# A change to a kernel

A Trainium2 kernel in Tile. Each change is traced through the code before it is run; then its result is given, and at the end why.

## The inputs

From the reference program:

~~~python
D_MODEL = 2048
BATCH = 1
SEQ = 256
DEPTH = 1
CHUNK = 64
GDN_HEAD_DIM = 128
GDN_WIDTH = D_MODEL // 2
GDN_HEADS = GDN_WIDTH // GDN_HEAD_DIM
SC_WIDTH = D_MODEL - GDN_WIDTH
GDN_CONV = 4
SC_CONV = 3
FFN_CONV = 3
N_MEM = 256
XATTN_HEADS = 4
XATTN_HEAD_DIM = D_MODEL // XATTN_HEADS
D_FF = ((8 * D_MODEL // 3 + 255) // 256) * 256
N_MIX_IN = 4 * GDN_WIDTH + 2 * GDN_HEADS + 3 * SC_WIDTH
EPS = 1e-6
Q_BLOCK = 128
HEAD_WIDTH = 128
MLA_HEADS = (D_MODEL // 2) // HEAD_WIDTH
MLA_NOPE_DIM = 128
MLA_ROPE_DIM = 64
MLA_V_DIM = 128
MLA_QK_DIM = MLA_NOPE_DIM + MLA_ROPE_DIM
MLA_Q_RANK = 768
MLA_KV_RANK = 512
MLA_WIDTH = MLA_HEADS * MLA_V_DIM
FOX_HEADS = (D_MODEL // 2) // HEAD_WIDTH
FOX_HEAD_DIM = HEAD_WIDTH
FOX_WIDTH = FOX_HEADS * FOX_HEAD_DIM
D_MIX = MLA_WIDTH + FOX_WIDTH
ROPE_THETA = 10000.0
NORM_EPS = 1e-6
IN_SPLITS = (MLA_Q_RANK, MLA_KV_RANK, MLA_ROPE_DIM, MLA_WIDTH,
             FOX_WIDTH, FOX_WIDTH, FOX_WIDTH, FOX_HEADS, FOX_WIDTH)
def setup_inputs(seed=0):
    out = dict(first_inputs(seed))
    for name, value in second_inputs(seed + 1).items():
        if name != "x":
            out[name + "_2"] = value
    return out
def setup_inputs(seed=0):
    import zlib
    import numpy as np
    out = dict(_drawn_inputs(seed))
    spreads = {}
    factors = {'gdn_out_norm': 7.736,
     'xattn_norm': 8.0,
     'mem_norm': 8.0,
     'ffn_norm': 4.529,
     'g_q_latent_2': 8.0,
     'g_kv_latent_2': 6.037,
     'g_post_2': 30.931,
     'b_forget_2': 64.0}
    for name, (base, spread) in spreads.items():
        noise = np.random.default_rng([zlib.crc32(name.encode()), seed]).standard_normal(out[name].shape)
        drawn = base * np.exp(spread * noise) if base else spread * noise
        out[name] = __import__('jax').numpy.asarray(drawn.astype(out[name].dtype))
    for name, factor in factors.items():
        out[name] = (out[name] * factor).astype(out[name].dtype)
    return out
~~~

## The kernel

This version passes the check below. Parts that the changes do not touch are left out, as marked.

~~~python
import math
from contextlib import ExitStack
import numpy as np
import concourse.bass as bass
import concourse.tile as tile
from concourse import mybir
F32 = mybir.dt.float32
F32R = mybir.dt.float32r
I32 = mybir.dt.int32
AF = mybir.ActivationFunctionType
ALU = mybir.AluOpType
AX = mybir.AxisListType
PSUM = bass.MemoryType.PSUM
MUL, ADD, SUB, MAXI, MINI = ALU.mult, ALU.add, ALU.subtract, ALU.max, ALU.min
P = 128
TOK = 256
D = 2048
KD = D // P
EPS = 1e-6
DFF = 5632
NFF = DFF // P
BIG = 1.0e30
_C = {}
_n = 0
for _name, _w in (
    ("mix", 16), ("xat", 16), ("memn", 16), ("ffn", 16), ("fin", 16), ("pre", 16),
    ("gconv", 96), ("sconv", 24), ("fconv", 264), ("gout", 1), ("gq", 6), ("gkv", 4),
    ("alog", 8), ("dtb", 8), ("bf", 8), ("invf", 1), ("sign", 1), ("hpi", 1),
):
    _C[_name] = (_n, _w)
    _n += _w
NCOL = _n
LEVELS = (16, 32, 64)
NMAT = 4 + len(LEVELS) + 2
MEM_AT = 100
WARM = 5
SECTIONS = ((0, 16), (16, 32), (32, 44))
class Ev:
    def __init__(self):
        self.ok = False
class XT(Ev):
    def __init__(self, b=None):
        super().__init__()
        if b is not None:
            self.make(b)
    def make(self, b):
        self.t = b.S("x", dt=F32R)
        self.hi = self.t[:, 0:TOK]
        self.lo = self.t[:, TOK : 2 * TOK]
class Job(list):
    def __init__(self):
        super().__init__()
        self.st = {"joined": False}
    def join(self):
        self.st["joined"] = len(self) == 2
        return self
class Half:
    def __init__(self, b, n):
        self.b, self.sl, self.ok = b, {}, [False] * n
    def __getitem__(self, i):
        if i // 2 not in self.sl:
            self.sl[i // 2] = self.b.S("hf")
        return self.sl[i // 2][:, (i % 2) * TOK : (i % 2 + 1) * TOK]
    def slab(self, j):
        self[2 * j]
        return self.sl[j]
def fl(ap):
    return ap.bitcast(F32)
def r3(ap, n):
    return ap.rearrange("p (a b) -> p a b", a=n)
def bc(col, n):
    return col.unsqueeze(2).to_broadcast([P, col.shape[1], n])
def bcm(mat, n):
    return mat.unsqueeze(1).to_broadcast([P, n, mat.shape[1]])
def block_rows(d):
    return bass.AP(tensor=d.tensor, offset=0, ap=[[P, P], [P * P + P, 4], [1, P]])
def block_diag(d):
    return bass.AP(tensor=d.tensor, offset=0, ap=[[16 * P + 16, 32], [P, 16], [1, 16]])
class Builder:
    LOOK_HI = 3
    LOOK_LO = 2
    NRAW = 8
    def __init__(self, ctx, tc, A):
        self.tc, self.nc, self.A = tc, tc.nc, A
        nc = self.nc
        self.V, self.AC, self.G, self.T = nc.vector, nc.scalar, nc.gpsimd, nc.tensor
        self.cp = ctx.enter_context(tc.tile_pool(name="cp", bufs=1))
        self.wp = ctx.enter_context(tc.tile_pool(name="wp", bufs=1))
        self.sp = ctx.enter_context(tc.tile_pool(name="sp", bufs=1))
        self.mp = ctx.enter_context(tc.tile_pool(name="mp", bufs=4, space=PSUM))
        self.dp = ctx.enter_context(tc.tile_pool(name="dp", bufs=1, space=bass.MemoryType.DRAM))
        self.qp = ctx.enter_context(tc.tile_pool(name="qp", bufs=4, space=PSUM))
        self.n = 0
        self.gens, self.fresh, self.posts = [], [], []
        self.psfree, self.mmlive = 4, 0
    def _t(self, pool, w, tag, bufs, nm, dt):
        self.n += 1
        return pool.tile([P, w], dt, tag=tag, bufs=bufs, name=f"{nm}{self.n}")
    def S(self, nm, dt=F32):
        return self._t(self.sp, 512, "s", 55, nm, dt)
    def H(self, nm):
        return self._t(self.sp, TOK, "h", 18, nm, F32)
    def Cc(self, nm):
        return self._t(self.sp, 16, "c", 40, nm, F32)
    def ps(self):
        assert self.psfree > 0
        self.psfree -= 1
        return self._t(self.qp, 512, "q", 4, "ps", F32)
    def psdone(self, n=1):
        self.psfree += n
    def pre(self):
        while not self.pres:
            yield
        return self.pres.pop(0)
    def col(self, name, i=0, n=1):
        o = _C[name][0] + i
        return self.cst[:, o : o + n]
    def add(self, gen):
        self.fresh.append(gen)
    def step(self):
        for g in list(self.gens):
            try:
                next(g)
            except StopIteration:
                self.gens.remove(g)
        self.gens += self.fresh
        self.fresh = []
    def need(self, ev):
        n = 0
        while not ev.ok:
            self.run_posts()
            self.step()
            n += 1
            assert n < 300, "work that never gets ready"
    def run_posts(self):
        while self.posts and all(e.ok for e in self.posts[0][0]):
            _, g = self.posts.pop(0)
            try:
                next(g)
                self.fresh.append(g)
            except StopIteration:
                pass
    def unit(self, src, F, mm, post=None):
        return (src, F, mm, post)
    def mmbank(self):
        n = 0
        while self.mmlive >= 4:
            self.run_posts()
            if self.mmlive >= 4:
                self.step()
            n += 1
            assert n < 300, "no bank gets free"
        self.mmlive += 1
        return self._t(self.mp, 512, "m", 4, "mm", F32)
    def rel(self):
        self.mmlive -= 1
    def highs(self, ps, hi, j0, xs, k0, n, first):
        for j in range(n):
            x = xs[k0 + j]
            self.need(x)
            self.T.matmul(ps, hi[:, (j0 + j) * P : (j0 + j + 1) * P], x.t, start=first and j == 0, stop=False)
    def lows(self, ps, lo, j0, xs, k0, n):
        for j in range(n):
            self.T.matmul(ps[:, 0:TOK], lo[:, (j0 + j) * P : (j0 + j + 1) * P], xs[k0 + j].hi,
                          start=False, stop=False)
    def blocks(self, ps, hi, lo, j0, xs, k0, n, first, last, held=()):
        m = n - 1 if last else n
        self.highs(ps, hi, j0, xs, k0, m, first)
        if last:
            self.need(xs[k0 + m])
        for h in held:
            self.lows(ps, *h)
        self.lows(ps, lo, j0, xs, k0, n)
        if last:
            self.T.matmul(ps, hi[:, (j0 + m) * P : (j0 + m + 1) * P], xs[k0 + m].t, start=first and m == 0, stop=True)
    def merge(self, ps, out):
        t = self.H("mg")
        self.AC.copy(t, ps[:, TOK:])
        yield
        self.V.tensor_tensor(out, ps[:, 0:TOK], t, ADD)
        self.rel()
    def times(self, ps, out, R):
        t = self.H("ms")
        yield from self.merge(ps, t)
        while not R.ok:
            yield
        dst = out
        if not isinstance(out, bass.AP):
            dst = yield from out
        self.V.tensor_tensor(dst, t, R.b, MUL)
        return dst
    def scaled_pre(self, ps, R):
        pre = []
        def get():
            pre.append((yield from self.pre()))
            return pre[0][:, 4:]
        yield from self.times(ps, get(), R)
        return pre[0]
    def jobB(self, w, ui, parts, xs, post, srcs=None):
        units, k0 = Job(), 0
        st = units.st
        K = sum(parts)
        for i, nk in enumerate(parts):
            def mm(hi, lo, k0=k0, nk=nk):
                if k0 == 0:
                    st["ps"] = self.mmbank()
                    if st["joined"]:
                        self.highs(st["ps"], hi, 0, xs, 0, nk, True)
                        st["held"] = [(lo, 0, xs, 0, nk)]
                        return
                self.blocks(st["ps"], hi, lo, 0, xs, k0, nk, k0 == 0, k0 + nk == K, st.pop("held", ()))
            last = i == len(parts) - 1
            pf = (lambda: [((), post(st["ps"]))]) if last else None
            src = self.A[w][ui + i] if srcs is None else srcs[i]
            units.append(self.unit(src, nk * P, mm, pf))
            k0 += nk
        return units
    def jobB_pair(self, w, ui, nk, xs, posts):
        st = {}
        def mm(hi, lo):
            for n in range(2):
                st[n] = self.mmbank()
                self.blocks(st[n], hi, lo, n * nk, xs, 0, nk, True, True)
        pf = lambda: [((), posts[n](st[n])) for n in range(2)]
        return [self.unit(self.A[w][ui], 2 * nk * P, mm, pf)]
    def jobA(self, w, ui, K, xs, post, ready=(), early=None):
        st, units, held = {}, [], []
        n = K // 2
        def half(hi, lo, i, t):
            for j in range(2):
                k = 2 * i + j
                x = xs[k]
                self.need(x)
                c, s, ps = slice(j * 512, (j + 1) * 512), slice(t * P, (t + 1) * P), st["ps"][t]
                self.T.matmul(ps, x.hi[:, s], hi[:, c], start=k == 0, stop=False)
                self.T.matmul(ps, x.hi[:, s], lo[:, c], start=False, stop=False)
                self.T.matmul(ps, x.lo[:, s], hi[:, c], start=False, stop=k == K - 1)
        for i in range(n):
            def mm(hi, lo, i=i):
                if i == 0:
                    st["ps"] = [self.mmbank(), self.mmbank()]
                half(hi, lo, i, 0)
                held.append((hi, lo, i))
                if early and n - 1 > i >= n - self.LOOK_LO - 2:
                    return
                if early and i == n - 1:
                    for _ in early(st["ps"][0]):
                        pass
                while held:
                    half(*held.pop(0), 1)
            last = i == n - 1
            pf = (lambda: [(ready, post(st["ps"]))]) if last else None
            units.append(self.unit(self.A[w][ui + i], 1024, mm, pf))
        return units
    @staticmethod
    def skew(jobs, m):
        out = []
        for i in range(max(len(j) for j in jobs[:m])):
            for j in jobs[:m]:
                if i < len(j):
                    out.append(j[i])
        for j in jobs[m:]:
            out += j.join()
        return out
    def load(self, i):
        if i < len(self.units):
            src, F = self.units[i][:2]
            r = self._t(self.wp, 1024, "raw", self.NRAW, "raw", F32)
            self.nc.sync.dma_start(r[:, 0:F], src[:, 0:F])
            self.raw[i] = r
    def split_hi(self, i):
        if i < len(self.units):
            F = self.units[i][1]
            hi = self._t(self.wp, 1024, "whi", self.LOOK_HI + 1, "whi", F32R)
            self.AC.copy(hi[:, 0:F], self.raw[i][:, 0:F])
            self.whi[i] = hi
    def split_lo(self, i):
        if i < len(self.units):
            F = self.units[i][1]
            lo = self._t(self.wp, 1024, "wlo", self.LOOK_LO + 2, "wlo", F32R)
            self.V.tensor_tensor(lo[:, 0:F], self.raw.pop(i)[:, 0:F], fl(self.whi[i][:, 0:F]), SUB)
            self.wlo[i] = lo
            self.load(i + self.NRAW)
    def stream(self, units, hooks):
        for i in range(len(self.whi), self.LOOK_HI):
            self.split_hi(i)
        for i in range(len(self.wlo), self.LOOK_LO):
            self.split_lo(i)
        for i, u in enumerate(units):
            self.split_hi(i + self.LOOK_HI)
            self.split_lo(i + self.LOOK_LO)
            for h in hooks.get(id(u), ()):
                h()
            u[2](self.whi.pop(i), self.wlo.pop(i))
            if u[3] is not None:
                self.posts += u[3]()
            self.run_posts()
            self.step()
        while self.posts or self.gens or self.fresh:
            self.run_posts()
            self.step()
    def split(self, src, x, s=slice(0, TOK)):
        self.AC.copy(x.hi[:, s], src)
        self.V.tensor_tensor(x.lo[:, s], src, fl(x.hi[:, s]), SUB)
    def rsq(self, v, w):
        y, q = self.Cc("ry")[:, 0:w], self.Cc("rq")[:, 0:w]
        self.AC.activation(y, v, AF.Sqrt)
        yield
        self.V.reciprocal(y, y)
        self.V.tensor_tensor(q, y, y, MUL)
        self.V.scalar_tensor_tensor(q, q, -0.5, v, MUL, MUL)
        self.V.scalar_tensor_tensor(y, q, 1.5, y, ADD, MUL)
        return y
    def split_tile(self, src):
        hi, lo = self.S("th", dt=F32R), self.S("tl", dt=F32R)
        self.AC.copy(hi, src)
        self.V.tensor_tensor(lo, src, fl(hi), SUB)
        return hi, lo
    def mm3(self, ps, a, b, first, last):
        self.T.matmul(ps, a[0], b[0], start=first, stop=False)
        self.T.matmul(ps, a[0], b[1], start=False, stop=False)
        self.T.matmul(ps, a[1], b[0], start=False, stop=last)
    def sums(self, accs):
        yield
        while self.psfree < 1:
            yield
        ps = self.ps()
        for i, a in enumerate(accs):
            a = a if isinstance(a, list) else [a]
            for t in range(2):
                for j, b in enumerate(a):
                    self.T.matmul(ps[:, 2 * i + t : 2 * i + t + 1], b[:, t * P : (t + 1) * P],
                                  self.ones[:, 0:1], start=j == 0, stop=j == len(a) - 1)
        return ps
    def spread(self, cols, n):
        w = self.S("dg")
        for i in range(n):
            self.V.tensor_scalar(w[:, i * P : (i + 1) * P], self.ones, cols[:, i : i + 1], None, MUL)
        yield
        yield
        while self.psfree < 1:
            yield
        ps = self.ps()
        for i in range(n):
            self.T.transpose(ps[:, i * P : (i + 1) * P], w[:, i * P : (i + 1) * P], self.ident)
        return ps
    def g_rms(self, R, acc, width):
        ps = yield from self.sums([acc])
        yield
        v = self.Cc("v")[:, 0:2]
        self.V.tensor_scalar(v, ps[:, 0:2], 1.0 / width, EPS, MUL, ADD)
        self.psdone()
        R.c = yield from self.rsq(v, 2)
        ps = yield from self.spread(R.c, 2)
        yield
        R.b = self.H("rb")
        self.AC.copy(R.b, ps[:, 0:TOK])
        self.psdone()
        R.ok = True
    def prep(self, src, gain, x, acc, first):
        self.AC.activation(x.hi, src, AF.Identity, scale=gain)
        if first:
            self.AC.activation(acc, src, AF.Square)
        else:
            sq = self.H("sq")
            self.AC.activation(sq, src, AF.Square)
            self.G.tensor_tensor(acc, acc, sq, ADD)
        yield
        self.V.scalar_tensor_tensor(x.lo, src, gain, fl(x.hi), MUL, SUB)
        x.ok = True
    def conv(self, pre, taps, K):
        t = self.H("cv")
        o = 4 - (K - 1)
        yield
        self.AC.activation(t, pre[:, o : o + TOK], AF.Identity, scale=taps[:, 0:1])
        yield
        for j in range(1, K):
            self.V.scalar_tensor_tensor(t, pre[:, o + j : o + j + TOK], taps[:, j : j + 1], t, MUL, ADD)
        self.pres.append(pre)
        return t
    def constants(self):
        nc, A = self.nc, self.A
        self.cst = self.cp.tile([P, NCOL], F32, name="cst")
        self.mats = self.cp.tile([P, NMAT * P], F32, name="mats")
        self.neg = self.cp.tile([P, 3 * P], F32, name="neg")
        self.mixg = self.cp.tile([P, KD], F32, name="mixg")
        nc.scalar.dma_start(self.mixg, A["cst"][:, 0:KD])
        m = lambda i: self.mats[:, i * P : (i + 1) * P]
        self.ident, self.ones, self.upper, self.causal = m(0), m(1), m(2), m(3)
        self.lev = [m(4 + i) for i in range(len(LEVELS))]
        self.eye16 = self.mats[:, (NMAT - 2) * P :]
        self.pres = [self.cp.tile([P, 4 + TOK], F32, name=f"pre{i}") for i in range(4)]
        for p in self.pres:
            self.G.memset(p[:, 0:4], 0.0)
    def late_constants(self):
        self.nc.sync.dma_start(self.mats, self.A["mats"])
        self.nc.sync.dma_start(self.cst, self.A["cst"])
    def bias(self):
        for i in (0, 2):
            self.G.tensor_copy(self.neg[:, i * P : (i + 1) * P], self.causal)
        self.G.memset(self.neg[:, P : 2 * P], 0.0)
    def first_x(self):
        nc = self.nc
        self.xs = [XT(self) for _ in range(KD)]
        raws = [self.S("xr") for _ in range(8)]
        def get(j, q):
            q.dma_start(raws[j], self.A["xT"][:, j * 512 : (j + 1) * 512])
        get(0, nc.sync)
        get(1, nc.scalar)
        self.load(0)
        get(3, nc.scalar)
        get(2, nc.sync)
        warm = self.Cc("warm")
        self.V.memset(warm, 0.0)
        self.AC.activation(warm, warm, AF.Identity)
        z = self.zero = self.S("zero")
        self.V.memset(z, 0.0)
        ps = self.ps()
        for _ in range(WARM):
            self.T.matmul(ps[:, 0:TOK], z[:, 0:P], z[:, 0:TOK], start=True, stop=True)
        self.psdone()
        self.load(1)
        for j in (4, 5):
            get(j, nc.sync)
        self.load(2)
        for j in (6, 7):
            get(j, nc.sync)
        for i in range(3, self.NRAW):
            self.load(i)
            if i == 4:
                self.late_constants()
        src = [raws[k // 2][:, (k % 2) * TOK : (k % 2 + 1) * TOK] for k in range(KD)]
        for k in range(KD):
            g, x = self.mixg[:, k : k + 1], self.xs[k]
            self.AC.activation(x.hi, src[k], AF.Identity, scale=g)
            self.V.scalar_tensor_tensor(x.lo, src[k], g, fl(x.hi), MUL, SUB)
            x.ok = True
            if k in (1, 7, 9):
                self.split_hi((1, 7, 9).index(k))
            if k in (7, 9):
                self.split_lo((7, 9).index(k))
        self.add(self.g_first(raws))
    def g_first(self, raws):
        sqs = []
        yield
        for j in range(8):
            sqs.append(self.S("sq"))
            self.AC.activation(sqs[j], raws[j], AF.Square)
            if 0 < j < 4:
                self.G.tensor_tensor(sqs[0], sqs[0], sqs[j], ADD)
            if j > 4:
                self.V.tensor_tensor(sqs[4], sqs[4], sqs[j], ADD)
            yield
        acc = sqs[0]
        self.G.tensor_tensor(acc, acc, sqs[4], ADD)
        self.bias()
        yield
        yield
        acc = [acc[:, i * TOK : (i + 1) * TOK] for i in range(2)]
        yield from self.g_rms(self.r_mix, acc, D)
        self.r2_mix = self.H("r2")
        self.G.tensor_tensor(self.r2_mix, self.r_mix.b, self.r_mix.b, MUL)
    def softplus(self, z, w):
        m, n, y, e = (self.Cc("sp")[:, 0:w] for _ in range(4))
        V = self.V
        V.tensor_scalar(m, z, 0.0, None, MAXI)
        V.scalar_tensor_tensor(n, z, -1.0, z, MUL, MINI)
        self.AC.activation(y, n, AF.Exp)
        yield
        V.tensor_scalar(n, y, 1.0, None, ADD)
        V.tensor_scalar(e, n, -1.0, None, ADD)
        V.tensor_tensor(e, y, e, SUB)
        self.AC.activation(y, n, AF.Ln)
        V.tensor_tensor(m, m, e, ADD)
        yield
        V.tensor_tensor(m, m, y, ADD)
        return m
    def p_ba(self, ps):
        V, AC = self.V, self.AC
# ... lines 480 to 491 left out
        V.tensor_copy(b3, q3[:, :, 0:8])
        V.tensor_tensor(z3, q3[:, :, 32:40], bcm(self.col("dtb", 0, 8), 2), ADD)
        self.psdone()
        n, m = self.Cc("n"), self.Cc("m")
# ... lines 496 to 499 left out
        ea = self.Cc("ea")[:, 0:8]
        AC.activation(ea, self.col("alog", 0, 8), AF.Exp)
        sp = yield from self.softplus(z, 16)
        V.tensor_scalar(n, n, 1.0, None, ADD)
        V.reciprocal(n, n)
        self.beta = self.gb
        V.tensor_tensor(self.beta, n, m, MUL)
        g = self.Cc("g")
        V.scalar_tensor_tensor(r3(g, 2), r3(sp, 2), -1.0, bcm(ea, 2), MUL, MUL)
        yield
        yield
# ... lines 511 to 516 left out
        G = self.gG
        V.tensor_copy(G, q[:, 0:16])
        ed = self.Cc("ed")
        V.tensor_tensor(ed, q[:, 16:32], G, SUB)
        self.psdone()
        V.tensor_scalar(ed, ed, 0.0, None, MINI)
# ... lines 523 to 525 left out
        for g in range(2):
            for t in range(2):
# ... lines 528 to 530 left out
                e = self.S("E")
                V.tensor_tensor(r3(e, 4), r3(q, 4), bc(c, P), SUB)
                self.psdone()
                V.scalar_tensor_tensor(e, e, -1.0, e, MUL, MINI)
# ... lines 535 to 538 left out
    def p_qkv(self, j, h, dst):
        def post(ps):
            pre = yield from self.scaled_pre(ps, self.r_mix)
            t = yield from self.conv(pre, self.col("gconv", j * 4, 4), 4)
            yield
            self.AC.activation(dst[h], t, AF.Silu)
            dst.ok[h] = True
        return post
    def p_z(self, dst, h):
        def post(ps):
            t = self.H("z")
            yield from self.times(ps, t, self.r_mix)
            yield
            self.AC.activation(dst[h], t, AF.Silu)
            dst.ok[h] = True
        return post
    def g_gdn(self, g, t, done, base):
        V, AC, G, T = self.V, self.AC, self.G, self.T
# ... lines 557 to 561 left out
        lo, hi = lambda h: slice(h * P, h * P + 64), lambda h: slice(h * P + 64, (h + 1) * P)
        gs = slice(t * 8 + g * 4, t * 8 + g * 4 + 4)
        def get(n=1):
            while self.psfree < n:
                yield
            return [self.ps() for _ in range(n)]
        while not (self.gates.ok and all(kT.ok) and all(qT.ok)):
            yield
        E = self.dec[g, t]
# ... lines 571 to 627 left out
        L = self.S("L")
# ... lines 629 to 635 left out
        X = self.S("X")
# ... lines 637 to 640 left out
        for s in range(len(LEVELS)):
# ... lines 642 to 646 left out
            Y = self.S("Y")
# ... lines 648 to 656 left out
            if s + 2 < len(LEVELS):
                L = self.S("L")
# ... lines 659 to 765 left out
    def g_base(self, base):
        V = self.V
# ... lines 768 to 773 left out
        spent = 0
# ... lines 775 to 784 left out
    def g_groups(self):
        zero = self.zero
        self.dA = [self.dp.tile([4 * P + 4, P], F32, name=f"dA{t}") for t in range(2)]
        self.dX = [self.dp.tile([4 * P + 4, P], F32, name=f"dX{t}") for t in range(2)]
# ... lines 789 to 806 left out
        def post_c(ps):
            self.scc[f] = self.H("scc")
            yield from self.merge(ps, self.scc[f])
        def post_h(ps):
            t = self.H("sch")
            yield from self.merge(ps, t)
            pre = yield from self.pre()
            self.V.tensor_tensor(t, t, self.scc[f], MUL)
            yield
            self.G.tensor_tensor(pre[:, 4:], t, self.r2_mix, MUL)
            yield
            t = yield from self.conv(pre, self.col("sconv", f * 3, 3), 3)
            self.scv[f] = t
        def post_b(ps):
            b = self.H("scb")
            yield from self.times(ps, b, self.r_mix)
            while f not in self.scv:
                yield
            self.V.tensor_tensor(b, b, self.scv[f], MUL)
            x = self.y[8 + f] = XT(self)
            self.AC.copy(x.hi, b)
            yield
            self.V.tensor_tensor(x.lo, b, fl(x.hi), SUB)
            x.ok = True
# ... lines 831 to 834 left out
        def load(j):
            rs[j] = self.S("mr")
            self.nc.sync.dma_start(rs[j], self.A["memT"][:, j * 512 : (j + 1) * 512])
# ... lines 838 to 857 left out
    def p_scaled(self, dst, n, R):
        def post(ps):
            def get():
                return dst[n]
                yield
            yield from self.times(ps, get(), R)
            dst.ok[n] = True
            return
            yield
        return post
    def p_query(self, x):
        def post(ps):
            t = self.H("xq")
            yield from self.merge(ps, t)
            x.make(self)
            self.AC.copy(x.hi, t)
            yield
            self.V.tensor_tensor(x.lo, t, fl(x.hi), SUB)
            x.ok = True
        return post
    def p_plain(self, dst, n):
        def post(ps):
            yield from self.merge(ps, dst[n])
            dst.ok[n] = True
        return post
    def p_values(self, dst, n, R):
        def post(ps):
            for t in range(2):
                v = dst[t, n] = self.S("val")
                self.AC.activation(v, ps[t], AF.Identity, scale=R.c[:, t : t + 1])
                self.rel()
            return
            yield
        return post
    def p_resid(self, n, xs, gain, acc, after=None):
        def post(ps):
            r = self.res[n]
            self.V.tensor_tensor(r, ps[:, TOK:], r, ADD)
            self.V.tensor_tensor(r, ps[:, 0:TOK], r, ADD)
            self.rel()
            xs[n] = XT(self)
            yield from self.prep(r, self.col(gain, n), xs[n], acc, n == 0)
            if n == KD - 1:
                yield
                yield from after()
        return post
    def g_xhead(self, h):
        V, AC, T = self.V, self.AC, self.T
        Q = self.xq[h]
# ... lines 907 to 921 left out
        mx, nm, sm = (self.Cc("sm")[:, 0:2] for _ in range(3))
# ... lines 923 to 967 left out
    def p_gate(self, i):
        def post(ps):
            pre = yield from self.scaled_pre(ps, self.r_f)
            t = yield from self.conv(pre, self.col("fconv", i * 3, 3), 3)
            yield
            self.AC.activation(t, t, AF.Silu)
            self.fg[i] = t
        return post
    def p_up(self, i):
        def post(ps):
            pre = yield from self.scaled_pre(ps, self.r_f)
            t = yield from self.conv(pre, self.col("fconv", (NFF + i) * 3, 3), 3)
            while i not in self.fg:
                yield
            self.V.tensor_tensor(t, t, self.fg[i], MUL)
            x = self.u[i]
            self.AC.copy(x.hi, t)
            yield
            self.V.tensor_tensor(x.lo, t, fl(x.hi), SUB)
            x.ok = True
        return post
    def p_down(self, n, last):
        def post(ps):
            r = self.res[n]
            self.V.tensor_tensor(r, ps[:, TOK:], r, ADD)
            self.V.tensor_tensor(r, ps[:, 0:TOK], r, ADD)
            self.rel()
            if not last:
                return
            x = self.x2[n] = XT(self)
            gf, g12 = self.col("fin", n), self.g12[:, n : n + 1]
            self.AC.activation(x.hi, r, AF.Identity, scale=g12)
            first = n == 0
            s1, s2 = (self.acc1, self.acc2) if first else (self.H("s1"), self.H("s2"))
            self.AC.activation(s1, r, AF.Square)
            self.AC.activation(s2, r, AF.Square, scale=gf)
            yield
            self.V.scalar_tensor_tensor(x.lo, r, g12, fl(x.hi), MUL, SUB)
            x.ok = True
            if not first:
                self.G.tensor_tensor(self.acc1, self.acc1, s1, ADD)
                self.G.tensor_tensor(self.acc2, self.acc2, s2, ADD)
            self.G.tensor_scalar(r, r, gf, None, MUL)
            if n == KD - 1:
                yield
                yield from self.g_two_norms()
        return post
    def g_two_norms(self):
        V = self.V
# ... lines 1017 to 1031 left out
        b = self.S("rr")
        self.AC.copy(b, ps)
        self.psdone()
        self.r1b, self.rr.b = b[:, 0:TOK], b[:, TOK:]
# ... lines 1036 to 1038 left out
    def g_turn(self):
        dma = self.nc.sync.dma_start
        d = self.dp.tile([D, TOK], F32, name="turn")
        rows = d.rearrange("(n p) c -> p n c", p=P)
        for j in range(8):
# ... lines 1044 to 1048 left out
            self.V.transpose(t, self.res.slab(j))
            self.res.sl.pop(j)
            yield
            dma(rows[:, 2 * j : 2 * j + 2, :], r3(t, 2))
        yield
        yield
        for t in range(2):
            for n in range(4):
                x = self.S("xt")
                for q in range(4):
                    o = n * 16 * 32 * TOK + 32 * (4 * t + q)
                    dma(r3(x[32 * q : 32 * q + 32], 16),
                        bass.AP(tensor=d.tensor, offset=o, ap=[[TOK, 32], [32 * TOK, 16], [1, 32]]))
                self.xt[t, n] = x
                yield
    def p_lat(self, n, count, xs, gain, acc, R, width):
        def post(ps):
            z = self.H("lat")
            yield from self.merge(ps, z)
            x = xs[n] = XT(self)
            g = self.col(gain, n)
            self.AC.activation(x.hi, z, AF.Identity, scale=g)
            sq = acc if n == 0 else self.H("lsq")
            self.AC.activation(sq, z, AF.Square)
            if n:
                self.G.tensor_tensor(acc, acc, sq, ADD)
            yield
            self.V.scalar_tensor_tensor(x.lo, z, g, fl(x.hi), MUL, SUB)
            x.ok = True
            if n == count - 1:
                while not self.rr.ok:
                    yield
                q = yield from self.sums([acc])
                yield
                v = self.Cc("lv")[:, 0:2]
                self.V.scalar_tensor_tensor(v, q[:, 0:2], 1.0 / width, self.epsv2, MUL, ADD)
                self.psdone()
                R.c = yield from self.rsq(v, 2)
                q = yield from self.spread(R.c, 2)
                yield
                R.b = self.H("lrb")
                self.AC.copy(R.b, q[:, 0:TOK])
                self.psdone()
                R.ok = True
        return post
    def g_rope_tables(self):
        V, AC = self.V, self.AC
        pi_ = self._t(self.sp, TOK, "h", 18, "pos", I32)
        self.nc.sync.dma_start(pi_, self.A["pos"])
        yield
        a, n, tab = self.H("ang"), self.H("nn"), self.S("tab")
        V.tensor_copy(a, pi_)
        V.tensor_scalar(a, a, self.col("invf"), None, MUL)
        magic = 12582912.0
        V.tensor_scalar(n, a, 1.0 / (2 * math.pi), magic, MUL, ADD)
        V.tensor_scalar(n, n, -magic, None, ADD)
        yield
        c1 = 6.28125
        c2 = float(np.float32(np.floor((2 * math.pi - c1) * 2 ** 22) / 2 ** 22))
        c3 = float(np.float32(2 * math.pi - c1 - c2))
        for c in (c1, c2, c3):
            V.scalar_tensor_tensor(a, n, -c, a, MUL, ADD)
        V.tensor_scalar(a, a, 3.1415925, -3.1415925, MINI, MAXI)
        yield
        self.sin, self.cos = tab[:, 0:TOK], tab[:, TOK:]
        AC.activation(self.sin, a, AF.Sin, scale=self.col("sign"))
        V.scalar_tensor_tensor(n, a, -1.0, a, MUL, MAXI)
        AC.activation(self.cos, n, AF.Sin, scale=-1.0, bias=self.col("hpi"))
        self.tab.ok = True
    def rope(self, r, q, outs):
        nc, rows = self.nc, 64 * len(outs)
        sw = self.H("sw")
        for i in range(rows // 32):
            j = i ^ 1
            nc.sync.dma_start(sw[i * 32 : i * 32 + 32, :], r[j * 32 : j * 32 + 32, :])
        self.need(self.tab)
        yield
# ... lines 1126 to 1132 left out
    def p_rf(self, ps):
        V = self.V
# ... lines 1135 to 1143 left out
        yield from self.rope(r, self.kr, [self.kr[0:64]])
        self.nc.sync.dma_start(self.kr[64:128], self.kr[0:64])
        self.kr_ev.ok = True
        z = self.Cc("fz")
        V.tensor_tensor(r3(z, 2), r3(q[:, 0:TOK], 2)[:, :, 64:72], bcm(self.col("bf", 0, 8), 2), ADD)
        self.psdone()
        V.tensor_scalar(z, z, -1.0, None, MUL)
        sp = yield from self.softplus(z, 16)
        lf = self.Cc("lf")
        V.tensor_scalar(lf, sp, -1.0, None, MUL)
        yield
        while self.psfree < 1:
# ... lines 1156 to 1164 left out
    def p_qrope(self, j):
        def post(ps):
            r, q, z = self.H("qr"), self.H("qq"), [self.qr[2 * j + i] for i in range(2)]
            for i in range(2):
                self.G.memset(z[i][64 - 64 * i : 128 - 64 * i], 0.0)
            yield from self.merge(ps, r)
            yield
            yield from self.rope(r, q, [z[i][64 * i : 64 * i + 64] for i in range(2)])
            for i in range(2):
                self.qr.ok[2 * j + i] = True
        return post
    def g_head(self, score, vals, hcol, out, i, mla):
        V, AC, T = self.V, self.AC, self.T
        spans = ((0, 0, P), (1, P, 3 * P))
        bias = None
        if not mla:
# ... lines 1181 to 1186 left out
            bias = self.S("fb")
            V.scalar_tensor_tensor(bias[:, 0:P], ps[:, 0:P], cols[:, 0:1], self.neg[:, 0:P], SUB, ADD)
            V.scalar_tensor_tensor(bias[:, P : 3 * P], ps[:, 0:TOK], cols[:, 1:2], self.neg[:, P:], SUB, ADD)
            self.psdone()
# ... lines 1191 to 1233 left out
        out.ok[hcol] = True
    def g_chain(self, gens):
        for g in gens:
            yield from g
    def mla_score(self, h):
        def score(ps):
            kn, qn, kr, qr = self.kn[h], self.qn[h], self.kr, self.qr[h]
            for t, a, w in ((0, 0, P), (1, P, TOK)):
                s = slice(t * P, (t + 1) * P)
                self.T.matmul(ps[:, a : a + w], qn[:, s], kn[:, 0:w], start=True, stop=False)
                self.T.matmul(ps[:, a : a + w], qr[:, s], kr[:, 0:w], start=False, stop=True)
        score.ready = lambda: (self.kn.ok[h] and self.qn.ok[h] and self.qr.ok[h] and self.kr_ev.ok
                               and self.F_q.ok and self.rsq_ok())
        return score
    def rsq_ok(self):
        if not self.scaled:
            self.V.tensor_scalar(self.keep[:, 6:8], self.F_q.c, 192.0 ** -0.5, None, MUL)
            self.scaled = True
        return True
    def fox_score(self, h):
        def score(ps):
            k, q = self.fk[h], self.fq[h]
            for t, a, w in ((0, 0, P), (1, P, TOK)):
                s = slice(t * P, (t + 1) * P)
                self.T.matmul(ps[:, a : a + w], q[:, s], k[:, 0:w], start=True, stop=True)
        score.ready = lambda: self.fk.ok[h] and self.fq.ok[h]
        return score
    def p_outgate(self, i):
        def post(ps):
            g = self.H("og")
            yield from self.times(ps, g, self.rr)
            yield
            self.AC.activation(g, g, AF.Silu)
            while not self.oat.ok[i]:
                yield
            self.V.tensor_tensor(g, g, self.oat[i], MUL)
            x = self.y2[i]
            self.AC.copy(x.hi, g)
            yield
            self.V.tensor_tensor(x.lo, g, fl(x.hi), SUB)
            x.ok = True
        return post
    def p_last(self, n):
        def post(ps):
            if n == 0:
                self.ss = self.Cc("ss")
            for t in range(2):
                self.last_part(ps[t], t, n)
            if n == 2:
                warm = self.Cc("warm")
                self.AC.activation(warm[:, 0:1], self.ones[:, 0:1], AF.Sqrt)
            return
            yield
        return post
    def last_part(self, ps, t, n):
        o = self.og[t, n] = self.S("o")
        sq = self.S("sq")
        self.AC.activation(sq, ps, AF.Square, accum_out=self.ss[:, 4 * t + n : 4 * t + n + 1])
        self.V.tensor_tensor(o, ps, self.gpost[n], MUL)
        self.rel()
    def g_out(self, ps, t):
        V, AC, G = self.V, self.AC, self.G
        self.last_part(ps, t, 3)
        v = self.Cc("v")[:, 0:1]
        V.tensor_reduce(v, self.ss[:, 4 * t : 4 * t + 4], AX.X, ADD)
        V.tensor_scalar(v, v, 1.0 / D, EPS, MUL, ADD)
        r = yield from self.rsq(v, 1)
        for m in range(4):
            o, x = self.og[t, m], self.xt[t, m]
            V.scalar_tensor_tensor(o, o, r, x, MUL, ADD)
            q = self.nc.scalar if m % 2 and t else self.nc.sync
            q.dma_start(self.A["out"][t * P : (t + 1) * P, m * 512 : (m + 1) * 512], o)
    @staticmethod
    def order(gd, zz, sc):
        return gd[0:12] + zz[0:4] + sc[0:6] + gd[12:24] + zz[4:8] + sc[6:]
    def build(self):
        A = self.A
        self.constants()
        keep = self.cp.tile([P, 96], F32, name="keep")
# ... lines 1313 to 1322 left out
        def at(u, f):
            hooks.setdefault(id(u), []).append(f)
        class Lazy(dict):
            def __init__(s, b):
                super().__init__()
                s.b = b
            def __missing__(s, k):
                n = 0
                while k not in s:
                    s.b.run_posts()
                    s.b.step()
                    n += 1
                    assert n < 400, "an operand that is never made"
                return s[k]
        self.y, self.xm = Lazy(self), Lazy(self)
        self.raw = {}
        h8 = (8, 8)
        W = "w_mix_in"
# ... lines 1341 to 1366 left out
        def load_res():
            for j in range(8):
                self.nc.sync.dma_start(self.res.slab(j), A["xT"][:, j * 512 : (j + 1) * 512])
        def after_x():
            yield from self.g_rms(self.r_x, self.acc_x, D)
            self.rs_x = self.keep[:, 8:10]
            self.V.tensor_scalar(self.rs_x, self.r_x.c, 512.0 ** -0.5, None, MUL)
        def after_f():
            yield from self.g_rms(self.r_f, self.acc_f, D)
        def resid(n, xs, gain, accname, after):
            def post(ps):
                if n == 0:
                    setattr(self, accname, self.H(accname))
                yield from self.p_resid(n, xs, gain, getattr(self, accname), after)(ps)
            return post
# ... lines 1382 to 1401 left out
        for si, (a, b) in enumerate(SECTIONS):
            jobs = []
            for i in range(a, b):
                def mk(i=i):
                    self.u[i] = XT(self)
# ... lines 1407 to 1409 left out
                jobs += [jg, ju]
            units += self.skew(jobs, 3 if si == 0 else 1)
            n_ = b - a
            class Sec:
                def __init__(s, a):
                    s.a = a
                def __getitem__(s, k):
                    return self.u[s.a + k]
            last = si == len(SECTIONS) - 1
            base = sum(2 * 16 for x in SECTIONS[:si])
            parts = (8, n_ - 8)
            down = []
            for n in range(16):
                down.append(self.jobB("w_ffn_down", base + 2 * n, parts, Sec(a), self.p_down_(n, last)))
            d = self.skew(down, 4)
            if si == 0:
                at(d[0], lambda: self.add(self.g_rope_tables()))
            units += d
        W = "w_in_2"
        rr = (self.rr,)
        kvl, ql = Lazy(self), Lazy(self)
        def lat(n, count, xs, gain, name, R, width):
            def post(ps):
                if n == 0:
                    setattr(self, name, self.H(name))
                yield from self.p_lat(n, count, xs, gain, getattr(self, name), R, width)(ps)
            return post
        pj = lambda n, post: self.jobB(W, 2 * n, h8, self.x2, post)
# ... lines 1438 to 1443 left out
        def mk_kr():
            self.kr = self.H("kr")
# ... lines 1446 to 1460 left out
        def mla():
            hs = [self.g_head(self.mla_score(h), self.mv, h, self.oat, h, True) for h in range(8)]
            self.add(self.g_chain(hs[0::2]))
            self.add(self.g_chain(hs[1::2]))
# ... lines 1465 to 1470 left out
        def mk_y(i):
            def f():
                self.y2[i] = XT(self)
            return f
        gates = [pj(11 + n if n < 8 else 27 + n, self.p_outgate(n)) for n in range(16)]
        def fox():
            hs = [self.g_head(self.fox_score(h), self.fvv, 8 + h, self.oat, h, False) for h in range(8)]
            self.add(self.g_chain(hs[0::2]))
            self.add(self.g_chain(hs[1::2]))
# ... lines 1480 to 1484 left out
        def load_gpost():
            for n in range(4):
                g = self.S("gp")
                self.nc.sync.dma_start(g, A["gpost"][:, n * 512 : (n + 1) * 512])
                self.gpost.append(g)
        at(gates[12][0], load_gpost)
        for n in range(3):
            units += self.jobA("w_out_2", 8 * n, 16, self.y2, self.p_last(n))
        units += self.jobA("w_out_2", 24, 16, self.y2, lambda ps: self.g_out(ps[1], 1),
                           early=lambda ps: self.g_out(ps, 0))
        self.units = units
        self.whi, self.wlo = {}, {}
        self.first_x()
        self.xs_l[:] = self.xs
        self.xs = None
        self.g12 = self.cp.tile([P, 16], F32, name="g12")
        self.V.tensor_tensor(self.g12, self.col("fin", 0, 16), self.col("pre", 0, 16), MUL)
        self.stream(units, hooks)
    def p_down_(self, n, last):
        def post(ps):
            if last and n == 0:
                self.acc1, self.acc2 = self.H("a1"), self.H("a2")
            yield from self.p_down(n, last)(ps)
        return post
def emit(tc, A):
    with ExitStack() as ctx:
        b = Builder(ctx, tc, A)
        with tc.manual_schedule():
            b.build()
def _colmajor(v, n):
    return np.ascontiguousarray(np.asarray(v, np.float32).reshape(n, P).T)
def _b(w):
    w = np.asarray(w)
    K, N = w.shape
    kt = K // P
    t = w.reshape(kt, P, N // P, P).transpose(2, 1, 0, 3)
    n = t.shape[0]
    return np.ascontiguousarray(t.reshape(n, P, kt // 8, 8 * P).transpose(0, 2, 1, 3)).reshape(-1, P, 8 * P)
def _a(w):
    w = np.asarray(w)
    K, N = w.shape
    t = w.reshape(K // P // 2, 2, P, N // 512, 512).transpose(3, 0, 2, 1, 4)
    return np.ascontiguousarray(t).reshape(-1, P, 1024)
def pack(i):
# ... lines 1529 to 1533 left out
    def put(name, a):
        s, w = _C[name]
        c[:, s : s + w] = a
    for n, k in (("mix", "mix_norm"), ("xat", "xattn_norm"), ("memn", "mem_norm"), ("ffn", "ffn_norm"),
                 ("fin", "final_norm"), ("pre", "g_pre_2")):
        put(n, _colmajor(f(i[k]).reshape(-1), 16))
    taps = lambda a: f(a).reshape(f(a).shape[0], -1, P).transpose(2, 1, 0).reshape(P, -1)
# ... lines 1541 to 1598 left out
def kernel(**inputs):
    import concourse.bacc as bacc
    from concourse.bass_utils import run_bass_kernel_spmd
    arrays = pack(inputs)
    nc = bacc.Bacc("TRN2", target_bir_lowering=False, num_devices=1)
    A = {k: nc.dram_tensor(k, v.shape, mybir.dt.from_np(v.dtype), kind="ExternalInput").ap()
         for k, v in arrays.items()}
    A["out"] = nc.dram_tensor("out", (TOK, D), F32, kind="ExternalOutput").ap()
    with tile.TileContext(nc) as tc:
        emit(tc, A)
    r = run_bass_kernel_spmd(nc, [arrays], core_ids=[0])
    return r.results[0]["out"].reshape(1, TOK, D)
~~~

## The check

Each version is built for the chip and then run in the instruction-level simulator with its race detector on. The run must end, and the outputs must be finite and agree with the reference within bounds. A version can fail by a data race, a semaphore race, a deadlock, NaN or inf, wrong values, a read of memory that it has not written, or a refusal by the build. The simulator fills memory that was never written with NaN and refuses most reads of bytes that still belong to an earlier tile. Tile gives a tile its slot at its first write; tiles of one tag take their slots in the order in which the code first writes them, while other ready work may be reordered; a deadlock over slots is found when the kernel is built.

## Change 1, to the kernel above

~~~diff
--- before.py
+++ after.py
@@ -33,7 +33,7 @@
 LEVELS = (16, 32, 64)
 NMAT = 4 + len(LEVELS) + 2
 MEM_AT = 100
-WARM = 5
+WARM = 6
 SECTIONS = ((0, 16), (16, 32), (32, 44))
 class Ev:
     def __init__(self):
@@ -47,6 +47,13 @@
         self.t = b.S("x", dt=F32R)
         self.hi = self.t[:, 0:TOK]
         self.lo = self.t[:, TOK : 2 * TOK]
+class Meter:
+    COST = {"scalar_tensor_tensor": 0.5, "tensor_tensor": 0.45, "tensor_reduce": 0.4, "activation": 0.45, "copy": 0.45}
+    def __init__(self, eng):
+        self.eng, self.spent = eng, 0.0
+    def __getattr__(self, name):
+        self.spent += self.COST.get(name, 0.2)
+        return getattr(self.eng, name)
 class Job(list):
     def __init__(self):
         super().__init__()
@@ -77,13 +84,14 @@
 def block_diag(d):
     return bass.AP(tensor=d.tensor, offset=0, ap=[[16 * P + 16, 32], [P, 16], [1, 16]])
 class Builder:
+    SPARE = (1.55, 1.7)
     LOOK_HI = 3
     LOOK_LO = 2
-    NRAW = 8
+    NRAW = 7
     def __init__(self, ctx, tc, A):
         self.tc, self.nc, self.A = tc, tc.nc, A
         nc = self.nc
-        self.V, self.AC, self.G, self.T = nc.vector, nc.scalar, nc.gpsimd, nc.tensor
+        self.V, self.AC, self.G, self.T = Meter(nc.vector), Meter(nc.scalar), nc.gpsimd, nc.tensor
         self.cp = ctx.enter_context(tc.tile_pool(name="cp", bufs=1))
         self.wp = ctx.enter_context(tc.tile_pool(name="wp", bufs=1))
         self.sp = ctx.enter_context(tc.tile_pool(name="sp", bufs=1))
@@ -92,6 +100,7 @@
         self.qp = ctx.enter_context(tc.tile_pool(name="qp", bufs=4, space=PSUM))
         self.n = 0
         self.gens, self.fresh, self.posts = [], [], []
+        self.left = [0.0, 0.0]
         self.psfree, self.mmlive = 4, 0
     def _t(self, pool, w, tag, bufs, nm, dt):
         self.n += 1
@@ -99,7 +108,7 @@
     def S(self, nm, dt=F32):
         return self._t(self.sp, 512, "s", 55, nm, dt)
     def H(self, nm):
-        return self._t(self.sp, TOK, "h", 18, nm, F32)
+        return self._t(self.sp, TOK, "h", 22, nm, F32)
     def Cc(self, nm):
         return self._t(self.sp, 16, "c", 40, nm, F32)
     def ps(self):
@@ -118,13 +127,22 @@
     def add(self, gen):
         self.fresh.append(gen)
     def step(self):
-        for g in list(self.gens):
+        m = (self.V, self.AC)
+        for i in range(2):
+            self.left[i] = min(self.left[i] + self.SPARE[i], self.SPARE[i])
+        now, self.fresh = self.fresh + self.gens, []
+        new = now[: len(now) - len(self.gens)]
+        self.gens += new
+        for g in now:
+            for i in range(2):
+                self.left[i] -= m[i].spent
+                m[i].spent = 0.0
+            if min(self.left) <= 0:
+                return
             try:
                 next(g)
             except StopIteration:
                 self.gens.remove(g)
-        self.gens += self.fresh
-        self.fresh = []
     def need(self, ev):
         n = 0
         while not ev.ok:
@@ -272,13 +290,16 @@
         if i < len(self.units):
             F = self.units[i][1]
             hi = self._t(self.wp, 1024, "whi", self.LOOK_HI + 1, "whi", F32R)
-            self.AC.copy(hi[:, 0:F], self.raw[i][:, 0:F])
+            self.nc.scalar.copy(hi[:, 0:F], self.raw[i][:, 0:F])
             self.whi[i] = hi
-    def split_lo(self, i):
+    def split_lo(self, i, parts=1):
         if i < len(self.units):
             F = self.units[i][1]
+            cuts = [(j * F // parts, (j + 1) * F // parts) for j in range(parts)]
             lo = self._t(self.wp, 1024, "wlo", self.LOOK_LO + 2, "wlo", F32R)
-            self.V.tensor_tensor(lo[:, 0:F], self.raw.pop(i)[:, 0:F], fl(self.whi[i][:, 0:F]), SUB)
+            r, h = self.raw.pop(i), fl(self.whi[i])
+            for c in cuts:
+                self.nc.vector.tensor_tensor(lo[:, c[0] : c[1]], r[:, c[0] : c[1]], h[:, c[0] : c[1]], SUB)
             self.wlo[i] = lo
             self.load(i + self.NRAW)
     def stream(self, units, hooks):
@@ -405,11 +426,10 @@
         raws = [self.S("xr") for _ in range(8)]
         def get(j, q):
             q.dma_start(raws[j], self.A["xT"][:, j * 512 : (j + 1) * 512])
-        get(0, nc.sync)
-        get(1, nc.scalar)
         self.load(0)
-        get(3, nc.scalar)
-        get(2, nc.sync)
+        get(0, nc.scalar)
+        for j in (1, 2, 3):
+            get(j, nc.sync)
         warm = self.Cc("warm")
         self.V.memset(warm, 0.0)
         self.AC.activation(warm, warm, AF.Identity)
@@ -432,13 +452,17 @@
         src = [raws[k // 2][:, (k % 2) * TOK : (k % 2 + 1) * TOK] for k in range(KD)]
         for k in range(KD):
             g, x = self.mixg[:, k : k + 1], self.xs[k]
-            self.AC.activation(x.hi, src[k], AF.Identity, scale=g)
+            if k == 0:
+                self.split_hi(0)
+            if k in (2, 3):
+                self.V.tensor_scalar(x.hi, src[k], g, None, MUL)
+            else:
+                self.AC.activation(x.hi, src[k], AF.Identity, scale=g)
             self.V.scalar_tensor_tensor(x.lo, src[k], g, fl(x.hi), MUL, SUB)
             x.ok = True
-            if k in (1, 7, 9):
-                self.split_hi((1, 7, 9).index(k))
             if k in (7, 9):
-                self.split_lo((7, 9).index(k))
+                self.split_hi((7, 9).index(k) + 1)
+                self.split_lo((7, 9).index(k), 2 if k == 7 else 1)
         self.add(self.g_first(raws))
     def g_first(self, raws):
         sqs = []
@@ -458,6 +482,7 @@
         yield
         acc = [acc[:, i * TOK : (i + 1) * TOK] for i in range(2)]
         yield from self.g_rms(self.r_mix, acc, D)
+        self.V.tensor_tensor(self.g12, self.col("fin", 0, 16), self.col("pre", 0, 16), MUL)
         self.r2_mix = self.H("r2")
         self.G.tensor_tensor(self.r2_mix, self.r_mix.b, self.r_mix.b, MUL)
     def softplus(self, z, w):
@@ -1093,7 +1118,7 @@
         return post
     def g_rope_tables(self):
         V, AC = self.V, self.AC
-        pi_ = self._t(self.sp, TOK, "h", 18, "pos", I32)
+        pi_ = self._t(self.sp, TOK, "h", 22, "pos", I32)
         self.nc.sync.dma_start(pi_, self.A["pos"])
         yield
         a, n, tab = self.H("ang"), self.H("nn"), self.S("tab")
@@ -1498,7 +1523,6 @@
         self.xs_l[:] = self.xs
         self.xs = None
         self.g12 = self.cp.tile([P, 16], F32, name="g12")
-        self.V.tensor_tensor(self.g12, self.col("fin", 0, 16), self.col("pre", 0, 16), MUL)
         self.stream(units, hooks)
     def p_down_(self, n, last):
         def post(ps):
~~~

### Trace

1. Hunks, in order.
- `WARM` 5 to 6: one more zero matmul into the warm "q" bank.
- `Meter`: wraps VectorE and ScalarE, counts cost per attribute fetch.
- `SPARE`, `NRAW` 8 to 7 (tag "raw"), `self.left`.
- Tag "h" bufs 18 to 22, in `H` and in `pi_`.
- `step`: fresh generators run at once and first; the loop returns when a budget is spent.
- `split_hi`/`split_lo` bypass the meter; `split_lo` may cut into `parts`.
- `first_x`: DMA order and queues; `split_hi(0)` at k=0; k=2,3 `x.hi` written by VectorE; `split_hi(1,2)` and `split_lo(0,1)` at k=7,9.
- The `g12` write moves from `build` to `g_first`.

2. Space. "raw" loses one slot of 1024×4 = 4096 B. "h" gains 4×256×4 = 4096 B. The net is 0, and both "h" sites say 22.

3. Warm bank. Six matmuls with `start=True, stop=True` write `ps[:, 0:TOK]` from the memset `z`; nothing reads the result.

4. "raw" ring with 7 slots. `first_x` loads 0, 1, 2, then `range(3, 7)`; `i == 4` still fires `late_constants`. `split_lo(i)` pops raw i, then issues `load(i + 7)`: split_lo(0) loads 7 into the slot of raw 0, whose readers `split_hi(0)` and the subtraction are already emitted. Stream trip 0: `split_hi(3)`, `split_lo(2)`, load 9. Trip 10: `split_hi(13)`; load 13 came from `split_lo(6)` in trip 4. The last trips are cut by `i < len(self.units)`. At most 7 raws are live.

5. Prologue splits. After `first_x`, whi holds {0,1,2} and wlo {0,1}, so the two lead-in loops of `stream` are empty. `split_hi(0)` reads `raw[0]`, loaded on the first line. `split_lo(1)` at k=9 needs whi 1, made at k=7. `split_lo(0, 2)`: F = 8×128 = 1024 for an `h8` unit, cuts (0,512) and (512,1024), covering all columns. `fl(self.whi[i])` now bitcasts the whole tile; `split_tile` calls `fl(hi)` on an unsliced tile too, and `S` tiles are handed to `dma_start` unsliced, so tiles act as access patterns.

6. VectorE write of float32r at k=2,3. `tensor_scalar(x.hi, src[k], g, None, MUL)` has an fp32 SBUF input, a [128,1] fp32 pointer scalar from `mixg`, and an F32R output. VectorE already writes F32R in `scalar_tensor_tensor(x.lo, ...)`, and the call form matches `spread`. The next instruction reads `fl(x.hi)` on the same engine; Tile records that dependency. `lo` = src·g − hi, so the pair sums correctly whatever the rounding. All operands start at partition 0.

7. All eight `raws` are loaded: 0 on scalar, 1 to 7 on sync. Tile tracks each DMA into its tile.

8. `g12`. The tile is created after `first_x` returns and before `stream`; `g_first` is only added, so its body runs inside `stream` and finds `self.g12`. Its write follows `g_rms(r_mix)`, right after `R.ok = True` with no yield between. The first read is in `p_down` with `last`, far downstream of everything that waits for `r_mix.ok`. Written before read.

9. `step` bookkeeping. `now` = fresh + gens; `new` is the fresh part; `self.gens += new`. A generator added during the loop lands in the new `self.fresh`. `remove(g)` finds every member of `now`. Progress: `left` rises by 1.55/1.7 a step, and a waiting generator spends nothing, so later ones get their turn once earlier ones block. A debt of 10 units is repaid in about 7 steps, under the limit of 300. A generator resumed by `run_posts` or `need` from inside `rope` could re-enter `step`; `need(self.tab)` returns at once when the tables, started at the first down unit, are done.

10. Does the budget break an order that rested on step counts? Program order defines Tile's dependencies, so an unguarded hand-over emitted late reads the wrong bytes or raises in Python. Printed hand-overs:
- `scaled_pre`, `times`, `p_up` (`while i not in self.fg`), `post_b`, `p_outgate`, `p_lat` carry explicit waits.
- `self.pres` is popped and appended under `pre()`'s wait.
- `post_h` reads `self.scc[f]` with no wait. `post_c` assigns it and emits `AC.copy(t, ...)` in its first segment, but `scc[f]` is written only in the second, `V.tensor_tensor(out, ps[:, 0:TOK], t, ADD)`. `post_h` reads it in its own second segment if `pres` is not empty.

11. Order of those two segments. `run_posts` puts `post_c` into fresh. At the step ending that unit it is first in `now` and runs if both budgets stay positive after subtracting what was spent since the last subtraction. If `left` is in debt the step returns with nothing run, and `post_c` moves to the tail of `gens`. A job of `h8` is two units, so `post_h` arrives two steps later and goes to the head of `now`, ahead of `post_c`. If `post_c` has been starved for those steps, `post_h` reads `scc[f]` before its write. Starvation is plausible: the sc jobs `sc[6:]` run while `g_gdn` chains, older in `gens`, spend the budget, and each overshoot carries debt. A refill to at most 1.55 minus a post's first segment (0.45 on ScalarE) leaves room when the prior debt is under about 1.2. Whether a `g_gdn` segment overshoots more cannot be formed: most of its lines (between 557 and 765) and the building of the job lists (1341 to 1366) are left out. The fault is possible, not shown.

12. `r2_mix` in `post_h` is read unguarded; it is assigned in the segment that sets `r_mix.ok`. `order` puts `sc[0:6]` behind 16 jobs, about 32 units with four "m" banks; `times` releases the bank before waiting on R. `g_first` needs about 17 resumptions and is the oldest generator, so it finishes well before, unless fresh posts starve it throughout; each spends about 0.45.

13. `p_resid`: n=0 writes `acc` in its first segment, each n adds in its first segment, in post order; `after()` follows. Safe. `p_down`: adds to `acc1`/`acc2` sit in second segments, and n=15 calls `g_two_norms` after one more yield. A starved n=14 stands ahead of n=15 in `gens` once both are there, so it runs before n=15's third segment. `p_lat` adds in its second segment, and the final `sums` yields first; the same list order covers it. `g_out` via `early` runs inline.

14. Slots. Delayed posts hold "h" tiles longer, met by 22 slots; "s" stays 55 and "c" 40. Later completion of consumers could exceed 55 live "s" tiles, which the build would report as a deadlock; the total cannot be formed. `mmbank` and `psfree` counters still bound both PSUM tags at 4.

15. Weighing. No fault is certain on the printed lines. Possible ones, in order: a slot deadlock at build from changed emission order (D), then the unguarded `scc[f]` read (G). The riskiest new access is that read in `post_h`; it is closed by `now, self.fresh = self.fresh + self.gens, []`, which resumes `post_c` first in the step after it is posted whenever budget remains. The forecast is a pass, with moderate confidence.

Verdict before the run: it passes the check (chance of passing: 62 in 100).

### Result

The version read memory that it had not written, or went out of bounds.

~~~text
RuntimeError: Attempt to read data for sbuf tensor scc533_2631 (id: 489) accessed memory that's potentially conflicting with
  - ms413_2014 (line 107, 
~~~

## Trying a fix

Step 11 found this: `post_h` overtakes a starved `post_c` and reads scc533 unwritten, over the older tile ms413, to which line 107 belongs; the message is cut there. Publish after `merge` and wait. `p_lat` has the same slip on `acc`; `r2_mix` gets a guard too.

~~~diff
--- before.py
+++ after.py
@@ -831,9 +831,12 @@
     def p_sc(self, kind, f):
         def post_c(ps):
-            self.scc[f] = self.H("scc")
-            yield from self.merge(ps, self.scc[f])
+            c = self.H("scc")
+            yield from self.merge(ps, c)
+            self.scc[f] = c
         def post_h(ps):
             t = self.H("sch")
             yield from self.merge(ps, t)
+            while f not in self.scc or not self.r_mix.ok:
+                yield
             pre = yield from self.pre()
             self.V.tensor_tensor(t, t, self.scc[f], MUL)
@@ -1091,4 +1094,6 @@
             z = self.H("lat")
             yield from self.merge(ps, z)
+            while n and 0 not in xs:
+                yield
             x = xs[n] = XT(self)
             g = self.col(gain, n)
~~~

The product in `post_h` now follows the write of `scc[f]`, and `p_lat` adds to `acc` only after job 0 has written it. No tile is added, but waiting generators hold "h" tiles longer, within 22 slots. That `scc` and `xs` are dictionaries is likely, from `scv` and `Lazy`. The build completed before this patch. The main risk is another overtaken hand-over in left-out lines, hidden until now. Chance of passing: 77 in 100.

The patched version passed the check.

The run confirms that the patched version passes; it was not run on a chip. The patch cures the read of `scc[f]` and keeps the whole change, giving up only the earlier emission of the rest of `post_h`, and of the rest of a later `p_lat` job while job 0 is behind. The `p_lat` guard closes an order that the printed code allows, but no run tested it alone. The failing version had already built with `self.r2_mix` unguarded, so that guard is not shown to be needed. The dictionary types were guessed at left-out lines.

## Why change 1 failed

The deciding rule comes from the code and the check: emission order defines the dependencies, so a read emitted before its write gets no wait, and the simulator refuses most reads of bytes of an earlier tile. The original `step` protected these lines: every generator in `gens` advanced on every step, oldest first, and fresh ones joined the tail. On a chip (not run) the multiply would use stale bytes and give wrong values.

The trace in hindsight. Steps 10 and 11 found the read and the overtaking. Step 15 went wrong: "it is closed by `now, self.fresh = self.fresh + self.gens, []`, which resumes `post_c` first in the step after it is posted whenever budget remains". That line opens the fault, together with the `return` on a spent budget. Step 15 assumed, unchecked, that budget remains on that one step. The printed loop moves fresh generators into `gens` before the budget test, so one step in debt costs `post_c` its priority for good, while `post_h` enters at the head.

Step 11's margin mixed two budgets: the 0.45 falls on ScalarE, whose 1.7 leaves 1.25 for prior debt, while VectorE's 1.55 is not charged for it. The trace's "about 1.2" does not follow from 1.55 − 0.45.

Step 13 was also wrong about `p_lat`, where it said that "the same list order covers it": `sq = acc if n == 0` writes `acc` only in the second segment of n = 0, so a fresh n = 1 could add into `acc` before a skipped n = 0 had written it. List order guards only the final `sums`. Step 10 had already counted `p_lat` among the hand-overs that carry explicit waits, but its printed wait is on `self.rr.ok` and does not cover `acc`. The slot deadlock ranked first in step 15 did not occur: the failing version built, and the patched version, with the same slot counts, passed.

To carry over. When a change to a generator scheduler adds an early exit or puts newer generators ahead of older ones, check every hand-over that has no explicit wait, and treat one whose writer can be skipped while its reader runs first as open.
